# A change to a kernel

A Trainium2 kernel in raw Bass for eight cores. Each change is traced through the code before it is run; then its result is given, and at the end why.

## The inputs

From the reference program:

~~~python
D_MODEL = 1024
BATCH = 16
SEQ = 2048
DEPTH = 1
DEC_BATCH = 16
DEC_SEQ = 32
PAST_LEN = 2048
CHUNK = 64
N_RET_HEADS = 4
RET_QK_DIM = D_MODEL // N_RET_HEADS
RET_V_DIM = 2 * RET_QK_DIM
RET_QK_WIDTH = N_RET_HEADS * RET_QK_DIM
RET_V_WIDTH = N_RET_HEADS * RET_V_DIM
CONV_WIDTH = D_MODEL
CONV_K = 3
FFN_CONV_K = 3
D_FF = 2816
ROPE_BASE = 10000.0
LN_EPS = 1e-5
ALPHA = (2.0 * DEPTH) ** 0.25
BETA = (8.0 * DEPTH) ** -0.25
SPLIT_SIZES = (RET_QK_WIDTH, RET_QK_WIDTH, RET_V_WIDTH, RET_V_WIDTH,
               CONV_WIDTH, CONV_WIDTH, CONV_WIDTH, D_MODEL, D_MODEL)
SPLIT_POINTS = tuple(int(s) for s in np.cumsum(SPLIT_SIZES)[:-1])
N_IN = int(sum(SPLIT_SIZES))
def setup_inputs(seed: int = 0) -> dict:
    key = jax.random.key(seed)
    ks = jax.random.split(key, 32)
    def nrm(k, shape, s):
        return jax.random.normal(k, shape, jnp.float32) * s
    D = D_MODEL
    col_scale = jnp.concatenate([
        jnp.ones((2 * RET_QK_WIDTH,), jnp.float32),
        jnp.full((RET_V_WIDTH,), BETA, jnp.float32),
        jnp.ones((N_IN - 2 * RET_QK_WIDTH - RET_V_WIDTH,), jnp.float32)])
    return {
        "x_prompt": nrm(ks[0], (BATCH, SEQ, D), 1.0),
        "x_sample": nrm(ks[1], (DEC_BATCH, DEC_SEQ, D), 1.0),
        "c_prompt": nrm(ks[2], (BATCH, D), 1.0),
        "c_sample": nrm(ks[3], (DEC_BATCH, D), 1.0),
        "state_retention": nrm(ks[4], (DEPTH, DEC_BATCH, N_RET_HEADS, RET_QK_DIM, RET_V_DIM), 0.1),
        "state_shortconv": nrm(ks[5], (DEPTH, DEC_BATCH, CONV_K - 1, CONV_WIDTH), 1.0),
        "state_ffn_conv": nrm(ks[6], (DEPTH, DEC_BATCH, FFN_CONV_K - 1, D_FF), 1.0),
        "ln_in_g": 1.0 + nrm(ks[7], (D,), 0.01),
        "ln_in_b": nrm(ks[8], (D,), 0.01),
        "w_mod": nrm(ks[9], (DEPTH, D, 6 * D), 0.5 * D ** -0.5),
        "b_mod": nrm(ks[10], (DEPTH, 6 * D), 0.01),
        "w_in": nrm(ks[11], (DEPTH, D, N_IN), D ** -0.5) * col_scale,
        "w_o_ret": nrm(ks[12], (DEPTH, RET_V_WIDTH, D), BETA * RET_V_WIDTH ** -0.5),
        "conv_w": nrm(ks[13], (DEPTH, CONV_K, CONV_WIDTH), CONV_K ** -0.5),
        "conv_b": nrm(ks[14], (DEPTH, CONV_WIDTH), 0.01),
        "w_o_conv": nrm(ks[15], (DEPTH, CONV_WIDTH, D), BETA * CONV_WIDTH ** -0.5),
        "w_out": nrm(ks[16], (DEPTH, D, D), BETA * D ** -0.5),
        "b_out": nrm(ks[17], (DEPTH, D), 0.01),
        "ln1_g": 1.0 + nrm(ks[18], (DEPTH, D), 0.01),
        "ln1_b": nrm(ks[19], (DEPTH, D), 0.01),
        "w_up": nrm(ks[20], (DEPTH, D, 2 * D_FF), D ** -0.5),
        "ffn_conv_w": nrm(ks[21], (DEPTH, FFN_CONV_K, D_FF), FFN_CONV_K ** -0.5),
        "ffn_conv_b": nrm(ks[22], (DEPTH, D_FF), 0.01),
        "w_down": nrm(ks[23], (DEPTH, D_FF, D), BETA * D_FF ** -0.5),
        "b_down": nrm(ks[24], (DEPTH, D), 0.01),
        "ln2_g": 1.0 + nrm(ks[25], (DEPTH, D), 0.01),
        "ln2_b": nrm(ks[26], (DEPTH, D), 0.01),
    }
~~~

## The kernel

This version passes the check below. Parts that the changes do not touch are left out, as marked.

~~~python
import numpy as np
import ml_dtypes
from contextlib import ExitStack
import concourse.bass as bass
import concourse.mybir as mybir
from concourse.bass_utils import run_bass_kernel_spmd
F32 = mybir.dt.float32
BF16 = mybir.dt.bfloat16
I32 = mybir.dt.int32
AF = mybir.ActivationFunctionType
ALU = mybir.AluOpType
D = 1024
H = 4
DK = 256
DV = 512
DFF = 2816
NFF = 22
SEQ = 2048
DEC_SEQ = 32
PAST = 2048
LN_EPS = 1e-5
ALPHA = 2.0 ** 0.25
NS = 6
NS0 = 10
GAMMA = [1.0 - 2.0 ** (-5.0 - h) for h in range(H)]
# ... lines 26 to 49 left out
class Pass:
    def __init__(self, idx, smp, seq, st):
        self.idx, self.smp, self.seq, self.st = idx, smp, seq, st
        if not smp:
# ... lines 54 to 71 left out
        self.rb = [(si, ib, o + ib * self.n, slot) for si, (o, L, slot) in enumerate(self.segs) for ib in range(L // self.n)]
        self.nb = len(self.blocks)
    def segs_in(self, tok0, nb):
        return [(max(o, tok0), min(o + L, tok0 + nb), slot) for (o, L, slot) in self.segs
                if max(o, tok0) < min(o + L, tok0 + nb)]
    def half(self, i):
        k = len(self.rb) // 2
        return range(i * k, (i + 1) * k)
    def score(self, rb):
        return rb if self.smp else [0, 4, 7, 9][rb]
PROMPT = [Pass(4 * q + s, False, q, s) for q in range(2) for s in range(4)]
SMP = Pass(8, True, 0, 0)
NP = len(PROMPT)
# ... lines 85 to 90 left out
        for at, new in ((("OT", 3), [("AL", P, 0)]), (("DY", 0), [("AL", P, 1)]), (("DG", 2), [("AL", P, 2)]), (("DY", 1), [("AL", P, 3)]),
                        (("DY", 2), [("AS", P, 0), ("AS", P, 1)]), (("DY", 3), [("AS", P, 2), ("AS", P, 3), ("AR", P, 0)]),
                        (("DY", 4), [("AN", P, 0)]), (("DG", 6), [("AT", P, 0), ("AH", P, 0), ("AN", P, 1)]),
                        (("DY", 5), [("AT", P, 1), ("AH", P, 1), ("AN", P, 2)]), (("DG", 7), [("AT", P, 2), ("AH", P, 2), ("AN", P, 3)]),
                        (("DY", 6), [("AT", P, 3), ("AH", P, 3)])):
            gaps[at] = gaps.get(at, []) + new
    return gaps
def head_tasks(P, ahead):
    before = PROMPT[P.idx - 1]
    out = [] if ahead else [("Q", P, 0), ("V", P, (0, 0)), ("V", P, (0, 1)), ("SG", P, (0, 0)), ("SG", P, (0, 1)), ("Q", P, 1),
                            ("V", P, (1, 0)), ("V", P, (1, 1))]
    out += [("SG", P, (1, 0)), ("SG", P, (1, 1)), ("C", P, 0), ("R1", P, 0), ("C", P, 1), ("YS", before, 0), ("YS", before, 1),
            ("R2", P, 0), ("V", P, (2, 0)), ("V", P, (2, 1)), ("YS", before, 2), ("YS", before, 3), ("ON", P, 0), ("C", P, 2),
            ("OT", P, 0), ("R1", P, 1), ("SG", P, (2, 0)), ("SG", P, (2, 1)), ("YR", before, (0, 4)), ("C", P, 3),
            ("R2", P, 1), ("Q", P, 2), ("ON", P, 1), ("V", P, (3, 0)), ("V", P, (3, 1)), ("OT", P, 1), ("Q", P, 3),
            ("SG", P, (3, 0)), ("SG", P, (3, 1)), ("R1", P, 2), ("C", P, 4), ("R2", P, 2), ("C", P, 5), ("ON", P, 2), ("C", P, 6),
            ("OT", P, 2), ("R1", P, 3), ("R2", P, 3), ("C", P, 7)]
    return out
def first_pass():
    P, nxt = PROMPT[0], PROMPT[1]
    both = [P, SMP]
    order = []
    for X in (SMP, P):
        order += [("AS", X, b) for b in range(X.nb)] + [("AR", X, 0)]
    for X in (SMP, P):
# ... lines 116 to 126 left out
    for kind, a in heads:
        if kind in ("M", "MA", "ROW"):
# ... lines 129 to 172 left out
def task_order():
    order = first_pass()
    for P in PROMPT[1:]:
# ... lines 176 to 183 left out
        for kind, a in gates:
# ... lines 185 to 210 left out
    P = PROMPT[-1]
# ... lines 212 to 214 left out
ORDER = task_order()
def panel_uses():
    uses, number, last = [], {}, []
    for i, (kind, P, a) in enumerate(ORDER):
        for key in panels_used(kind, a):
            at = (0 if P.smp else P.idx, key)
            if at not in number:
                number[at] = len(uses)
                uses.append(key)
                last.append(i)
            last[number[at]] = i
    return uses, number, last
USES, USE_NO, LAST_TASK = panel_uses()
FIRST_USE = {}
for _u, _key in enumerate(USES):
    FIRST_USE.setdefault(_key, _u)
FIRSTS = [u for u, key in enumerate(USES) if FIRST_USE[key] == u]
PANELS = [USES[u] for u in FIRSTS if USES[u][0] != "mod"]
PANEL_NO = {key: i for i, key in enumerate(PANELS)}
NPAN = len(PANELS)
def first(u):
    return FIRST_USE[USES[u]] == u
def kept(u):
    return first(u) and USES[u][0] != "mod"
def ring_slots():
    slot, before, owner = [], [], {}
    for u in range(len(USES)):
        free = range(NS0) if u < len(FIRSTS) - 18 else range(NS)
        s = min(free, key=lambda i: (owner.get(i, -1), i))
        slot.append(s)
        before.append(owner.get(s))
        owner[s] = u
    return slot, before
SLOT, BEFORE = ring_slots()
def slots_given_back():
    ptr, at_start, given = 0, [], []
    while BEFORE[ptr] is None:
        at_start.append(ptr)
        ptr += 1
    for i in range(len(ORDER)):
        now = []
        while ptr < len(USES) and LAST_TASK[BEFORE[ptr]] <= i:
            now.append(ptr)
            ptr += 1
        given.append(now)
    return at_start, given
AT_START, NEXT_USES = slots_given_back()
class Steps:
    def __init__(self, by, known):
        self.by, self.known, self.n, self.over = by, known, 0, {}
    def step(self, *names):
        self.n += self.by
        for name in names:
            self.over[name] = self.n
        return self.by
    def at(self, *name):
        return self.known[name] if self.known else 1
    def has(self, *name):
        return name in self.known
class Banks:
    def __init__(self):
        self.turn, self.held, self.bank, self.tile_in = 0, set(), {}, {}
    def take(self, tile, hold):
        while self.turn % 8 in self.held:
            self.turn += 1
        b = self.turn % 8
        self.turn += 1
        if hold:
            self.held.add(b)
        before = self.tile_in.get(b)
        self.bank[tile], self.tile_in[b] = b, tile
        return b, before
    def let_go(self, tile):
        self.held.discard(self.bank[tile])
def build_program():
    known = {}
    for _ in range(2):
        nc, known = emit_program(known)
    return nc
def emit_program(known):
    nc = bass.Bass("TRN2", target_bir_lowering=False, dynamic_dma_scratch_size=1024)
    def din(name, shape, dt=F32):
        return nc.dram_tensor(name, list(shape), dt, kind="ExternalInput").ap()
    def dout(name, shape, dt=F32):
        return nc.dram_tensor(name, list(shape), dt, kind="ExternalOutput").ap()
# ... lines 300 to 320 left out
    wbf = nc.dram_tensor("wbf", [NPAN, 128, 2048], BF16, kind="Internal").ap()
    grow = nc.dram_tensor("grow", [2, 4, 2, D], F32, kind="Internal").ap()
# ... lines 323 to 328 left out
    with es:
        def sb(name, shape, dt=F32):
            return es.enter_context(nc.sbuf_tensor(name, list(shape), dt))
# ... lines 332 to 348 left out
        onb = sb("onb", [128, 4, DV], BF16)
# ... lines 350 to 372 left out
        epst = sb("epst", [128, 4, H])
# ... lines 374 to 378 left out
        rowt = sb("rowt", [64, 128])
        st6 = sb("st6", [128, 4, 6, 2, 6])
        mv = sb("mv", [128, 4, 6, 2])
        rsq = sb("rsq", [128, 3, 4])
        rsqi = sb("rsqi", [128, 4], I32)
        rsA = sb("rsA", [128, 5, 2])
        rsH = sb("rsH", [128, 2, 6, 2])
        rsE = sb("rsE", [128, 5, 2])
        rsY = sb("rsY", [128, 5, 2])
        psb = [es.enter_context(nc.psum_tensor(f"ps{i}", [128, 512], F32)) for i in range(8)]
# ... lines 389 to 403 left out
        def ring(u):
            return ring6[:, SLOT[u], :] if SLOT[u] < NS else ring4[:, SLOT[u] - NS, :]
        def xrows(P, b):
            return xas[:64, :] if P.smp else xa[:, P.par, b, :]
        def hTv(P):
            return hs if P.smp else hT[:, P.par, :, :]
        def qkv(P, a, which, e):
            return qs[:, a % 2, which, e, :] if P.smp else qk[:, a % 2, which, e, :]
        def vv(P, a, rb):
            return vs[:P.n, a % 2, rb, :] if P.smp else vsb[:, a % 2, rb, :]
        def sgv(P, a):
            return sgs[:, a % 2, :, :] if P.smp else sgb[:, a % 2, :, :]
        def smv(P, i):
            return smTs[:P.n, i, :] if P.smp else smT[:, i, :]
        def ktv(P, rb):
            return ktoks[:P.n, rb, :] if P.smp else ktok[:, rb, :]
        def onv(P, rb):
            return onbs[:P.n, rb, :] if P.smp else onb[:, rb, :]
        def gatedv(P):
            return gateds if P.smp else gatedT
        def bgcv(P):
            return bgcs if P.smp else bgc
        def mergedv(P):
            return mergeds if P.smp else mergedT
        def actv(P):
            return acts if P.smp else actT
        def tv(P, i):
            return tmps[:, i, :] if P.smp else tmp[:, i, :]
        def stv(P, which, b):
            return (4 if P.smp else b), which
        def Sv(P, a, si):
            return S_s[a % 2][:, si, :, :] if P.smp else S_p[:, a, :, :]
        def gaterow(P, br, cols):
            return ptm2[:64, 1, cols] if P.smp else seqrow[:, br, 0, cols]
        def addrow(P, br):
            return ptm2[:64, 0, :] if P.smp else seqrow[:, br, 1, :]
        def sem(name):
            return es.enter_context(nc.semaphore(name))
        pe_done, act_done, dve_done, pool_done = sem("pe_done"), sem("act_done"), sem("dve_done"), sem("pool_done")
# ... lines 443 to 457 left out
        def bank(*tile):
            return psb[banks.bank[tile]]
        def uses_of_slot(u):
            return [v for v in range(u + 1) if SLOT[v] == SLOT[u]]
        def ring_loads(u):
            return 16 * len([v for v in uses_of_slot(u) if not first(v)])
        def kept_stores(u):
            return 16 * len([v for v in uses_of_slot(u) if kept(v)])
        def cast_loads(u):
            return 16 * len([v for v in uses_of_slot(u) if first(v)])
# ... lines 468 to 492 left out
            def load_state(a):
                for si in range(2):
                    sp.dma_start(out=S_s[a % 2][:, si, :, :], in_=sret[si, a].rearrange("e p v -> p e v")).then_inc(ss_in[a % 2], 16)
# ... lines 496 to 578 left out
        def tensor_program(t):
            def open_bank(*tile, hold=False):
                b, before = banks.take(tile, hold)
                if before is not None:
                    if not known or dve.has("free", *before):
                        t.wait_ge(dve_done, dve.at("free", *before))
                    else:
                        t.wait_ge(act_done, act.at("free", *before))
                return psb[b]
            def panel(P, *key):
                u = USE_NO[(0 if P.smp else P.idx, key)]
                if first(u):
                    t.wait_ge(cast_in[SLOT[u]], cast_loads(u))
                else:
                    t.wait_ge(ring_in[SLOT[u]], ring_loads(u))
                return ring(u), ("pan", u)
            t.wait_ge(early_in, 16 * 4)
            for kind, P, a in ORDER:
# ... lines 597 to 673 left out
                elif kind == "R2":
                    t.wait_ge(act_done, act.at("v", p, a, len(P.rb) - 1))
                    if not P.zero:
                        t.wait_ge(act_done, act.at("Sbf", p, a, len(P.segs) - 1))
                    for rb, (si, ib, t0, slot) in enumerate(P.rb):
                        ps = open_bank("o", p, a, rb, hold=True)
# ... lines 680 to 687 left out
                        i.then_inc(pe_done, pe.step(("o", p, a, rb)))
                    t.wait_ge(dve_done, dve.at("ktok", p, a, len(P.rb) - 1))
                    for si in range(len(P.segs)):
                        rbs = [rb for rb, x in enumerate(P.rb) if x[0] == si]
# ... lines 692 to 700 left out
                elif kind == "OT":
                    for rb, (si, ib, t0, slot) in enumerate(P.rb):
                        if rb % 2 == 0:
                            pt = open_bank("ot", p, a, rb // 2)[:].bitcast(BF16)
                        t.wait_ge(act_done, act.at("onb", p, a, rb))
                        for d in range(4):
                            o0 = (2 * d + rb % 2) * n
# ... lines 708 to 726 left out
                elif kind == "DY":
# ... lines 728 to 735 left out
                    ps = open_bank("yr", p, a)
                    t.wait_ge(dve_done, dve.at("gated", p, 3, len(P.rb) - 1))
                    for kc in range(16):
                        i = t.matmul(ps[:, 0:T], lhsT=wor[:, kc * 128:(kc + 1) * 128], rhs=gatedv(P)[:, kc, 0:T],
# ... lines 740 to 793 left out
        def scalar_program(s):
            def gelu(P, f):
                s.wait_ge(dve_done, dve.at("aconv", P.idx, f))
                y = tv(P, f % 4)[:, 0:P.T]
                s.activation(out=y, in_=y, func=AF.Gelu).then_inc(act_done, act.step(("gelu", P.idx, f)))
            for kind, P, a in ORDER:
                p, T, n = P.idx, P.T, P.n
# ... lines 801 to 806 left out
                elif kind in ("AN", "EN"):
                    which = int(kind == "EN")
                    nb, x = P.blocks[a][1], xrows(P, a)
                    sl = 4 if P.smp else a
                    rs = rsE if which else rsA
                    before = xnb_before[(p, which, a)]
                    s.wait_ge(dve_done, dve.at("rs", which, p, a))
                    if before:
                        s.wait_ge(pe_done, pe.at("hT", *before))
                    s.activation(out=xnb[:nb, :], in_=x, func=AF.Identity, bias=rs[:nb, sl, 1:2], scale=rs[:nb, sl, 0:1]) \
                        .then_inc(act_done, act.step(("xnb", p, which, a)))
                elif kind in ("AT", "ET"):
# ... lines 819 to 823 left out
                    s.activation(out=x, in_=x, func=AF.Identity, bias=rs[:nb, sl, 1:2], scale=rs[:nb, sl, 0:1]) \
                        .then_inc(act_done, act.step(("xn", p, which, a)))
                elif kind == "V":
                    a, half = a
                    if a >= 2:
                        s.wait_ge(pe_done, pe.at("kv", p, a - 2, len(P.segs) - 1, 1))
                    elif p and not P.smp:
                        s.wait_ge(pe_done, pe.at("kv", p - 1, a + 2, 0, 1))
# ... lines 832 to 835 left out
                elif kind == "SG":
                    a, j2 = a
                    if a >= 2:
                        s.wait_ge(dve_done, dve.at("gated", p, a - 2, len(P.rb) - 1))
                    elif p and not P.smp:
                        s.wait_ge(dve_done, dve.at("gated", p - 1, a + 2, 3))
# ... lines 842 to 860 left out
                                s.wait_ge(pe_done, pe.at("o", p - 2, a + 2, 3))
                        s.copy(out=Sbf[:, si if P.smp else a % 2, :, :], in_=Sv(P, a, si)).then_inc(act_done, act.step(("Sbf", p, a, si)))
                elif kind == "ON":
                    s.wait_ge(dve_done, dve.at("rsH", p, a))
                    if a:
                        s.wait_ge(pe_done, pe.at("ot", p, a - 1, len(P.rb) - 1))
                    elif p and not P.smp:
                        s.wait_ge(pe_done, pe.at("ot", p - 1, 3, 3))
                    for rb in range(len(P.rb)):
                        sl = 4 + rb if P.smp else rb
                        s.activation(out=onv(P, rb), in_=bank("o", p, a, rb)[:n, :], func=AF.Identity,
                                     bias=rsH[:n, a % 2, sl, 1:2], scale=rsH[:n, a % 2, sl, 0:1]) \
                            .then_inc(act_done, act.step(("free", "o", p, a, rb), ("onb", p, a, rb)))
                elif kind == "C":
                    u, y = tv(P, 2 * (a % 2)), tv(P, 2 * (a % 2) + 1)
# ... lines 876 to 918 left out
        for kind, P, a in ORDER:
            if kind in ("AN", "EN"):
                key = (P.idx, int(kind == "EN"), a)
                xnb_before[key], last = last, key
        def vector_program(v):
            def rsqrt(n, k, mean, var, eps, rs, *names):
                xe, yy, tt, ti = rsq[:n, 0, 0:k], rsq[:n, 1, 0:k], rsq[:n, 2, 0:k], rsqi[:n, 0:k]
                v.wait_ge(dve_done, dve.n)
                if isinstance(eps, float):
                    v.tensor_scalar(out=xe, in0=var, scalar1=eps, scalar2=None, op0=ALU.add).then_inc(dve_done, dve.step())
                else:
                    v.tensor_tensor(out=xe, in0=var, in1=eps, op=ALU.add).then_inc(dve_done, dve.step())
                v.wait_ge(dve_done, dve.n)
                v.tensor_scalar(out=ti, in0=xe.bitcast(I32), scalar1=1, scalar2=None, op0=ALU.arith_shift_right).then_inc(dve_done, dve.step())
                v.wait_ge(dve_done, dve.n)
                v.tensor_scalar(out=yy.bitcast(I32), in0=ti, scalar1=-1.0, scalar2=1597463007.0, op0=ALU.mult, op1=ALU.add) \
                    .then_inc(dve_done, dve.step())
                for it in range(3):
                    v.wait_ge(dve_done, dve.n)
                    v.tensor_tensor(out=tt, in0=yy, in1=yy, op=ALU.mult).then_inc(dve_done, dve.step())
                    v.wait_ge(dve_done, dve.n)
                    v.scalar_tensor_tensor(out=tt, in0=tt, scalar=-0.5, in1=xe, op0=ALU.mult, op1=ALU.mult).then_inc(dve_done, dve.step())
                    v.wait_ge(dve_done, dve.n)
                    v.scalar_tensor_tensor(out=yy if it < 2 else rs[:n, 0:k, 0], in0=tt, scalar=1.5, in1=yy, op0=ALU.add, op1=ALU.mult) \
                        .then_inc(dve_done, dve.step())
                v.wait_ge(dve_done, dve.n)
                v.scalar_tensor_tensor(out=rs[:n, 0:k, 1], in0=mean, scalar=-1.0, in1=rs[:n, 0:k, 0], op0=ALU.mult, op1=ALU.mult) \
                    .then_inc(dve_done, dve.step(*names))
            def row_stats(P, which, b):
                nb, x, sl = P.blocks[b][1], xrows(P, b), 4 if P.smp else b
                for i in range(2):
                    v.bn_stats(out=st6[:nb, which, sl, i, :], in_=x[:, i * 512:(i + 1) * 512]).then_inc(dve_done, dve.step())
                v.wait_ge(dve_done, dve.n)
                v.bn_aggr(out=mv[:nb, which, sl, :], in_=st6[:nb, which, sl, :, :].rearrange("p a b -> p (a b)")) \
                    .then_inc(dve_done, dve.step(("stats", which, P.idx, b)))
            def row_rsqrt(P, which, b0, k, rs):
                nb, sl = P.blocks[b0][1], 4 if P.smp else b0
                rsqrt(nb, k, mv[:nb, which, sl:sl + k, 0], mv[:nb, which, sl:sl + k, 1], LN_EPS, rs[:, sl:sl + k, :],
                      *[("rs", which, P.idx, b0 + i) for i in range(k)])
            def gated_up(P, f):
                v.wait_ge(act_done, act.at("gelu", P.idx, f))
                v.wait_ge(pe_done, pe.at("fg", P.idx, f))
                v.tensor_tensor(out=actv(P)[:, f, 0:P.T], in0=tv(P, f % 4)[:, 0:P.T], in1=bank("fg", P.idx, f)[:, 0:P.T], op=ALU.mult) \
                    .then_inc(dve_done, dve.step(("actT", P.idx, f), ("free", "fg", P.idx, f)))
            v.wait_ge(early_in, 16 * 4)
            v.tensor_copy(out=cTb[:], in_=cTt[:]).then_inc(dve_done, dve.step(("cTb",)))
            for kind, P, a in ORDER:
# ... lines 966 to 968 left out
                    v.tensor_tensor(out=modfm[:, 2 * a:2 * a + 2, :], in0=bank("mod", a)[:, 0:8].rearrange("p (a b) -> p a b", b=4),
                                    in1=bmt[:, 2 * a:2 * a + 2].unsqueeze(2).broadcast_to([128, 2, 4]), op=ALU.add) \
                        .then_inc(dve_done, dve.step(("free", "mod", a), ("modfm", a)))
                elif kind == "MA":
# ... lines 973 to 982 left out
                    v.tensor_tensor(out=mA[:, 2 * a + 1, :, :], in0=mA[:, 2 * a + 1, :, :], in1=modfm[:, shi * 8:(shi + 1) * 8, :],
                                    op=ALU.add).then_inc(dve_done, dve.step(("mA", a)))
                    if a == 0:
                        v.wait_ge(const_in, 16 * 8)
# ... lines 987 to 1002 left out
                elif kind == "AS":
                    if P.smp:
                        v.wait_ge(xs_in, 16)
                    else:
                        v.wait_ge(x_in[P.par][a], 16 * (p // 2 + 1))
                        if p:
                            v.wait_ge(dve_done, dve.at("rs", 0, p - 1, a))
                    row_stats(P, 0, a)
                elif kind == "AR":
                    if p and not P.smp:
                        v.wait_ge(act_done, act.at("xn", p - 1, 0, 3))
                    row_rsqrt(P, 0, 0, P.nb, rsA)
                elif kind in ("AH", "EH"):
                    which = int(kind == "EH")
                    tok0, nb = P.blocks[a]
                    if a == 0:
                        v.wait_ge(dve_done, dve.at("mA", which))
# ... lines 1020 to 1025 left out
                    for c in range(8):
                        for (a0, a1, slot) in P.segs_in(tok0, nb):
                            v.tensor_scalar(out=hTv(P)[:, c, a0:a1], in0=pt[:, c * 128 + a0 - tok0:c * 128 + a1 - tok0],
                                            scalar1=mA[:, 2 * which, c, slot:slot + 1], scalar2=mA[:, 2 * which + 1, c, slot:slot + 1],
                                            op0=ALU.mult, op1=ALU.add).then_inc(dve_done, dve.step(("free", "hT", p, which, a), ("hT", p, which, a)))
                elif kind == "Q":
                    cos, sin = (ropes if P.smp else rope)[:, 0, 0:T], (ropes if P.smp else rope)[:, 1, 0:T]
# ... lines 1033 to 1035 left out
                    for which in range(2):
                        v.wait_ge(pe_done, pe.at("qk", p, a, which, 0))
                        if which == 0:
                            if a >= 2:
                                v.wait_ge(pe_done, pe.at("o", p, a - 2, len(P.rb) - 1))
                            elif p and not P.smp:
                                v.wait_ge(pe_done, pe.at("o", p - 1, a + 2, 3))
# ... lines 1043 to 1052 left out
                        v.wait_ge(dve_done, dve.n)
                        v.tensor_tensor(out=qkv(P, a, which, 1), in0=t1, in1=t2, op=ALU.add).then_inc(dve_done, dve.step(("qk", p, a, which)))
                elif kind == "R1":
                    if a:
                        v.wait_ge(pe_done, pe.at("kv", p, a - 1, len(P.segs) - 1, 1))
                    elif p and not P.smp:
                        v.wait_ge(pe_done, pe.at("kv", p - 1, 3, 0, 1))
# ... lines 1060 to 1076 left out
                elif kind == "R2":
                    nrb, sl = len(P.rb), 4 if P.smp else 0
                    if a:
                        v.wait_ge(dve_done, dve.at("rsH", p, a - 1))
                    elif p and not P.smp:
                        v.wait_ge(dve_done, dve.at("rsH", p - 1, 3))
                    for rb in range(nrb):
                        v.wait_ge(pe_done, pe.at("o", p, a, rb))
                        v.bn_stats(out=st6[:n, 1, sl + rb, 0, :], in_=bank("o", p, a, rb)[:n, :]).then_inc(dve_done, dve.step())
                    for si in range(len(P.segs)):
                        if not P.zero:
# ... lines 1088 to 1097 left out
                                    .then_inc(dve_done, dve.step(("free", "kv", p, a, si, e), ("S", p, a, si, e)))
                    v.wait_ge(dve_done, dve.n)
                    for rb in range(nrb):
                        v.bn_aggr(out=mv[:n, 1, sl + rb, :], in_=st6[:n, 1, sl + rb, 0, :]).then_inc(dve_done, dve.step())
                    if a >= 2:
                        v.wait_ge(act_done, act.at("onb", p, a - 2, nrb - 1))
                    elif p and not P.smp:
                        v.wait_ge(act_done, act.at("onb", p - 1, a + 2, 3))
                    eps = epst[:n, 0:1, a].broadcast_to([n, nrb]) if P.smp else epst[:, 0:nrb, a]
                    rsqrt(n, nrb, mv[:n, 1, sl:sl + nrb, 0], mv[:n, 1, sl:sl + nrb, 1], eps, rsH[:, a % 2, sl:sl + nrb, :], ("rsH", p, a))
                elif kind == "OT":
                    v.wait_ge(act_done, act.at("sg", p, a))
                    for rb in range(0, len(P.rb), 2):
                        v.wait_ge(pe_done, pe.at("ot", p, a, rb + 1))
                        t0, pt = rb * n, bank("ot", p, a, rb // 2)[:].bitcast(BF16)[:, 0:8 * n]
# ... lines 1113 to 1115 left out
                elif kind == "C":
# ... lines 1117 to 1123 left out
                    for k in (1, 0):
                        for si, (o, L, slot) in enumerate(P.segs):
# ... lines 1126 to 1130 left out
                            v.scalar_tensor_tensor(out=y[:, o:o + L], in0=u[:, u0 - 2 + k:u0 - 2 + k + L], scalar=cwt[:, a, k:k + 1],
                                                   in1=y[:, o:o + L], op0=ALU.mult, op1=ALU.add).then_inc(dve_done, dve.step())
                    v.wait_ge(pe_done, pe.at("bg", p, a))
                    v.wait_ge(dve_done, dve.n)
# ... lines 1135 to 1143 left out
                elif kind == "E":
# ... lines 1145 to 1152 left out
                    for ch in range(2):
# ... lines 1154 to 1162 left out
                        v.wait_ge(dve_done, dve.n)
                        v.tensor_tensor(out=x, in0=x, in1=tm, op=ALU.add).then_inc(dve_done, dve.step(("mix", p, a, ch)))
                elif kind == "ES":
                    v.wait_ge(dve_done, dve.at("mix", p, a, 1))
                    if p and not P.smp:
                        v.wait_ge(dve_done, dve.at("rs", 1, p - 1, a))
                    row_stats(P, 2, a)
                elif kind == "ER":
                    if p and not P.smp:
                        v.wait_ge(act_done, act.at("xn", p - 1, 1, 3))
                    k, sl = min(P.nb, 2), 4 if P.smp else a
                    nb = P.blocks[a][1]
                    rsqrt(nb, k, mv[:nb, 2, sl:sl + k, 0], mv[:nb, 2, sl:sl + k, 1], LN_EPS, rsE[:, sl:sl + k, :],
                          *[("rs", 1, p, a + i) for i in range(k)])
                elif kind == "F":
                    f, y, fa = a, tv(P, a % 4), bank("fa", p, a)
                    for k in (1, 0):
# ... lines 1180 to 1212 left out
                elif kind == "GL":
                    x = xrows(P, a)
                    v.wait_ge(pool_done, pool.at("ffn", p, 0, a))
                    v.wait_ge(dve_done, dve.at("y", p - 1, a))
                    v.bn_stats(out=st6[:, 3, a, 0, :], in_=x[:, 0:512]).then_inc(dve_done, dve.step())
                    v.wait_ge(pe_done, pe.at("ffn", p, 1, a))
                    v.tensor_tensor(out=tmp[:, a, 0:512], in0=bank("ffn", p, 1, a)[:, :], in1=gaterow(P, 1, slice(512, 1024)),
                                    op=ALU.mult).then_inc(dve_done, dve.step(("free", "ffn", p, 1, a)))
                    v.wait_ge(dve_done, dve.n)
                    v.tensor_tensor(out=x[:, 512:1024], in0=x[:, 512:1024], in1=tmp[:, a, 0:512], op=ALU.add).then_inc(dve_done, dve.step())
                    v.wait_ge(dve_done, dve.n)
                    v.bn_stats(out=st6[:, 3, a, 1, :], in_=x[:, 512:1024]).then_inc(dve_done, dve.step())
                    v.wait_ge(dve_done, dve.n)
                    v.bn_aggr(out=mv[:, 3, a, :], in_=st6[:, 3, a, :, :].rearrange("p a b -> p (a b)")).then_inc(dve_done, dve.step())
                elif kind == "YS":
                    v.wait_ge(pool_done, pool.at("ffn", p, 1, a))
                    if p and not P.smp:
                        v.wait_ge(dve_done, dve.at("y", p - 1, a))
                    row_stats(P, 3, a)
                elif kind == "YR":
                    b0, k = a
                    nb, sl = P.blocks[0][1], 4 if P.smp else b0
                    rsqrt(nb, k, mv[:nb, 3, sl:sl + k, 0], mv[:nb, 3, sl:sl + k, 1], LN_EPS, rsY[:, sl:sl + k, :],
                          *[("rsY", p, b0 + i) for i in range(k)])
                elif kind == "YN":
                    nb, x, sl = P.blocks[a][1], xrows(P, a), 4 if P.smp else a
                    v.wait_ge(ptm2_in, 16)
                    v.wait_ge(dve_done, dve.at("rsY", p, a))
                    v.scalar_tensor_tensor(out=x, in0=x, scalar=mv[:nb, 3, sl, 0:1], in1=ptm2[:nb, 0, :], op0=ALU.subtract, op1=ALU.mult) \
                        .then_inc(dve_done, dve.step())
                    v.wait_ge(dve_done, dve.n)
# ... lines 1244 to 1246 left out
        for kind, P, a in ORDER:
# ... lines 1248 to 1252 left out
        def gpsimd_program(q):
            def cast_panel(u):
                key = USES[u]
                if BEFORE[u] is not None:
                    q.wait_ge(pe_done, pe.at("pan", BEFORE[u]))
                    if kept(BEFORE[u]):
                        q.wait_ge(wbf_out[SLOT[u]], kept_stores(BEFORE[u]))
                q.dma_start(out=ring(u), in_=wmod[key[1]] if key[0] == "mod" else wpan[PANEL_NO[key]]) \
                    .then_inc(cast_in[SLOT[u]], 16)
            for u in AT_START:
                cast_panel(u)
            q.memset(uh[:, 0:2, :, :], 0.0).then_inc(pool_done, pool.step())
            q.memset(ah[:, 0:2, :, :], 0.0).then_inc(pool_done, pool.step())
            q.wait_ge(const_in, 16 * 8)
            q.wait_ge(hist_in, 32)
            for (kind, P, a), uses in zip(ORDER, NEXT_USES):
                p, T, n = P.idx, P.T, P.n
                if kind != "C":
                    for u in uses:
                        if first(u):
                            cast_panel(u)
                if kind == "X":
                    which, b = a
                    x = xrows(P, b)
                    nb = P.blocks[b][1]
                    q.wait_ge(act_done, act.at("xn", p, which, b))
                    if P.smp:
                        q.wait_ge(srow_in[0], 32 * (which + 1))
# ... lines 1281 to 1285 left out
                    q.wait_ge(pool_done, pool.n)
                    q.tensor_tensor(out=x, in0=x, in1=addrow(P, which), op=ALU.add).then_inc(pool_done, pool.step(("xb", p, which, b)))
                elif kind == "C":
                    u = tv(P, 2 * (a % 2))
# ... lines 1290 to 1310 left out
                elif kind == "FH" and not P.zero:
                    for si, (o, L, slot) in enumerate(P.segs):
# ... lines 1313 to 1318 left out
                        q.wait_ge(pool_done, pool.n)
                        q.tensor_tensor(out=cc[:, :, 0], in0=cc[:, :, 0], in1=corr1[:], op=ALU.add).then_inc(pool_done, pool.step(("corr", p)))
                elif kind == "F" and not P.zero:
                    for si, (o, L, slot) in enumerate(P.segs):
# ... lines 1323 to 1327 left out
                elif kind == "GO":
                    for b, (tok0, nb) in enumerate(P.blocks):
                        xc = xrows(P, b)[:, a * 512:(a + 1) * 512]
                        q.wait_ge(pool_done, pool.at("xb", p, 1, b))
                        q.wait_ge(dve_done, dve.at("ffn", p, a, b))
                        q.tensor_tensor(out=xc, in0=xc, in1=tmp[:nb, b, 0:512], op=ALU.add).then_inc(pool_done, pool.step(("ffn", p, a, b)))
                if kind == "C":
                    for u in uses:
# ... lines 1336 to 1344 left out
def _lhs_panel(W, cols):
    sub = W[:, cols]
    return np.ascontiguousarray(sub.reshape(8, 128, 256).transpose(1, 0, 2).reshape(128, 2048))
def _rhs_panel(W, kcs, cols):
    out = np.zeros((128, 4, 512), np.float32)
    for i, kc in enumerate(kcs):
        out[:, i, :] = W[kc * 128:(kc + 1) * 128, cols]
    return out.reshape(128, 2048)
# ... lines 1353 to 1399 left out
    def tab(pos):
        ang = (pos.astype(np.float32)[None, :] * inv_freq[:, None]).astype(np.float32)
        a64 = ang.astype(np.float64)
        return np.stack([np.cos(a64), np.sin(a64)], axis=1).astype(np.float32)
# ... lines 1404 to 1424 left out
_CACHE = {}
def kernel(x_prompt, x_sample, c_prompt, c_sample, state_retention, state_shortconv, state_ffn_conv,
# ... lines 1427 to 1462 left out
    R = res.results
    y_prompt = np.concatenate([r["yp"] for r in R], axis=0)
    y_sample = np.concatenate([r["ys"].reshape(2, DEC_SEQ, D) for r in R], axis=0)
    def ret_state(lo):
        outs = []
        for r in R:
            a = r["rs_o"][lo:lo + 2]
            outs.append(a.transpose(0, 1, 3, 2, 4).reshape(2, H, DK, DV))
        return np.concatenate(outs, axis=0)[None]
    def hist_state(name, lo, nch):
        outs = []
        for r in R:
            a = r[name][lo:lo + 2]
            outs.append(a.transpose(0, 3, 2, 1).reshape(2, 2, nch * 128))
        return np.concatenate(outs, axis=0)[None]
# ... lines 1478 to 1483 left out
~~~

## The check

Each version is built for the chip and then run in the instruction-level simulator with its race detector on. The run must end, and the outputs must be finite and agree with the reference within bounds. A version can fail by a data race, a semaphore race, a deadlock, NaN or inf, wrong values, a read of memory that it has not written, or a refusal by the build. The simulator fills memory that was never written with NaN and refuses most reads of bytes that still belong to an earlier tile.

## Change 1, to the kernel above

~~~diff
--- before.py
+++ after.py
@@ -379,8 +379,7 @@
         rowt = sb("rowt", [64, 128])
         st6 = sb("st6", [128, 4, 6, 2, 6])
         mv = sb("mv", [128, 4, 6, 2])
-        rsq = sb("rsq", [128, 3, 4])
-        rsqi = sb("rsqi", [128, 4], I32)
+        rsq = sb("rsq", [128, 4])
         rsA = sb("rsA", [128, 5, 2])
         rsH = sb("rsH", [128, 2, 6, 2])
         rsE = sb("rsE", [128, 5, 2])
@@ -810,7 +809,7 @@
                     sl = 4 if P.smp else a
                     rs = rsE if which else rsA
                     before = xnb_before[(p, which, a)]
-                    s.wait_ge(dve_done, dve.at("rs", which, p, a))
+                    s.wait_ge(pool_done, pool.at("rs", which, p, a))
                     if before:
                         s.wait_ge(pe_done, pe.at("hT", *before))
                     s.activation(out=xnb[:nb, :], in_=x, func=AF.Identity, bias=rs[:nb, sl, 1:2], scale=rs[:nb, sl, 0:1]) \
@@ -861,7 +860,7 @@
                                 s.wait_ge(pe_done, pe.at("o", p - 2, a + 2, 3))
                         s.copy(out=Sbf[:, si if P.smp else a % 2, :, :], in_=Sv(P, a, si)).then_inc(act_done, act.step(("Sbf", p, a, si)))
                 elif kind == "ON":
-                    s.wait_ge(dve_done, dve.at("rsH", p, a))
+                    s.wait_ge(pool_done, pool.at("rsH", p, a))
                     if a:
                         s.wait_ge(pe_done, pe.at("ot", p, a - 1, len(P.rb) - 1))
                     elif p and not P.smp:
@@ -921,29 +920,6 @@
                 key = (P.idx, int(kind == "EN"), a)
                 xnb_before[key], last = last, key
         def vector_program(v):
-            def rsqrt(n, k, mean, var, eps, rs, *names):
-                xe, yy, tt, ti = rsq[:n, 0, 0:k], rsq[:n, 1, 0:k], rsq[:n, 2, 0:k], rsqi[:n, 0:k]
-                v.wait_ge(dve_done, dve.n)
-                if isinstance(eps, float):
-                    v.tensor_scalar(out=xe, in0=var, scalar1=eps, scalar2=None, op0=ALU.add).then_inc(dve_done, dve.step())
-                else:
-                    v.tensor_tensor(out=xe, in0=var, in1=eps, op=ALU.add).then_inc(dve_done, dve.step())
-                v.wait_ge(dve_done, dve.n)
-                v.tensor_scalar(out=ti, in0=xe.bitcast(I32), scalar1=1, scalar2=None, op0=ALU.arith_shift_right).then_inc(dve_done, dve.step())
-                v.wait_ge(dve_done, dve.n)
-                v.tensor_scalar(out=yy.bitcast(I32), in0=ti, scalar1=-1.0, scalar2=1597463007.0, op0=ALU.mult, op1=ALU.add) \
-                    .then_inc(dve_done, dve.step())
-                for it in range(3):
-                    v.wait_ge(dve_done, dve.n)
-                    v.tensor_tensor(out=tt, in0=yy, in1=yy, op=ALU.mult).then_inc(dve_done, dve.step())
-                    v.wait_ge(dve_done, dve.n)
-                    v.scalar_tensor_tensor(out=tt, in0=tt, scalar=-0.5, in1=xe, op0=ALU.mult, op1=ALU.mult).then_inc(dve_done, dve.step())
-                    v.wait_ge(dve_done, dve.n)
-                    v.scalar_tensor_tensor(out=yy if it < 2 else rs[:n, 0:k, 0], in0=tt, scalar=1.5, in1=yy, op0=ALU.add, op1=ALU.mult) \
-                        .then_inc(dve_done, dve.step())
-                v.wait_ge(dve_done, dve.n)
-                v.scalar_tensor_tensor(out=rs[:n, 0:k, 1], in0=mean, scalar=-1.0, in1=rs[:n, 0:k, 0], op0=ALU.mult, op1=ALU.mult) \
-                    .then_inc(dve_done, dve.step(*names))
             def row_stats(P, which, b):
                 nb, x, sl = P.blocks[b][1], xrows(P, b), 4 if P.smp else b
                 for i in range(2):
@@ -951,10 +927,6 @@
                 v.wait_ge(dve_done, dve.n)
                 v.bn_aggr(out=mv[:nb, which, sl, :], in_=st6[:nb, which, sl, :, :].rearrange("p a b -> p (a b)")) \
                     .then_inc(dve_done, dve.step(("stats", which, P.idx, b)))
-            def row_rsqrt(P, which, b0, k, rs):
-                nb, sl = P.blocks[b0][1], 4 if P.smp else b0
-                rsqrt(nb, k, mv[:nb, which, sl:sl + k, 0], mv[:nb, which, sl:sl + k, 1], LN_EPS, rs[:, sl:sl + k, :],
-                      *[("rs", which, P.idx, b0 + i) for i in range(k)])
             def gated_up(P, f):
                 v.wait_ge(act_done, act.at("gelu", P.idx, f))
                 v.wait_ge(pe_done, pe.at("fg", P.idx, f))
@@ -1006,12 +978,8 @@
                     else:
                         v.wait_ge(x_in[P.par][a], 16 * (p // 2 + 1))
                         if p:
-                            v.wait_ge(dve_done, dve.at("rs", 0, p - 1, a))
+                            v.wait_ge(pool_done, pool.at("rs", 0, p - 1, a))
                     row_stats(P, 0, a)
-                elif kind == "AR":
-                    if p and not P.smp:
-                        v.wait_ge(act_done, act.at("xn", p - 1, 0, 3))
-                    row_rsqrt(P, 0, 0, P.nb, rsA)
                 elif kind in ("AH", "EH"):
                     which = int(kind == "EH")
                     tok0, nb = P.blocks[a]
@@ -1077,9 +1045,9 @@
                 elif kind == "R2":
                     nrb, sl = len(P.rb), 4 if P.smp else 0
                     if a:
-                        v.wait_ge(dve_done, dve.at("rsH", p, a - 1))
+                        v.wait_ge(pool_done, pool.at("rsH", p, a - 1))
                     elif p and not P.smp:
-                        v.wait_ge(dve_done, dve.at("rsH", p - 1, 3))
+                        v.wait_ge(pool_done, pool.at("rsH", p - 1, 3))
                     for rb in range(nrb):
                         v.wait_ge(pe_done, pe.at("o", p, a, rb))
                         v.bn_stats(out=st6[:n, 1, sl + rb, 0, :], in_=bank("o", p, a, rb)[:n, :]).then_inc(dve_done, dve.step())
@@ -1098,13 +1066,7 @@
                                     .then_inc(dve_done, dve.step(("free", "kv", p, a, si, e), ("S", p, a, si, e)))
                     v.wait_ge(dve_done, dve.n)
                     for rb in range(nrb):
-                        v.bn_aggr(out=mv[:n, 1, sl + rb, :], in_=st6[:n, 1, sl + rb, 0, :]).then_inc(dve_done, dve.step())
-                    if a >= 2:
-                        v.wait_ge(act_done, act.at("onb", p, a - 2, nrb - 1))
-                    elif p and not P.smp:
-                        v.wait_ge(act_done, act.at("onb", p - 1, a + 2, 3))
-                    eps = epst[:n, 0:1, a].broadcast_to([n, nrb]) if P.smp else epst[:, 0:nrb, a]
-                    rsqrt(n, nrb, mv[:n, 1, sl:sl + nrb, 0], mv[:n, 1, sl:sl + nrb, 1], eps, rsH[:, a % 2, sl:sl + nrb, :], ("rsH", p, a))
+                        v.bn_aggr(out=mv[:n, 1, sl + rb, :], in_=st6[:n, 1, sl + rb, 0, :]).then_inc(dve_done, dve.step(("head", p, a)))
                 elif kind == "OT":
                     v.wait_ge(act_done, act.at("sg", p, a))
                     for rb in range(0, len(P.rb), 2):
@@ -1165,15 +1127,8 @@
                 elif kind == "ES":
                     v.wait_ge(dve_done, dve.at("mix", p, a, 1))
                     if p and not P.smp:
-                        v.wait_ge(dve_done, dve.at("rs", 1, p - 1, a))
+                        v.wait_ge(pool_done, pool.at("rs", 1, p - 1, a))
                     row_stats(P, 2, a)
-                elif kind == "ER":
-                    if p and not P.smp:
-                        v.wait_ge(act_done, act.at("xn", p - 1, 1, 3))
-                    k, sl = min(P.nb, 2), 4 if P.smp else a
-                    nb = P.blocks[a][1]
-                    rsqrt(nb, k, mv[:nb, 2, sl:sl + k, 0], mv[:nb, 2, sl:sl + k, 1], LN_EPS, rsE[:, sl:sl + k, :],
-                          *[("rs", 1, p, a + i) for i in range(k)])
                 elif kind == "F":
                     f, y, fa = a, tv(P, a % 4), bank("fa", p, a)
                     for k in (1, 0):
@@ -1223,21 +1178,16 @@
                     v.wait_ge(dve_done, dve.n)
                     v.bn_stats(out=st6[:, 3, a, 1, :], in_=x[:, 512:1024]).then_inc(dve_done, dve.step())
                     v.wait_ge(dve_done, dve.n)
-                    v.bn_aggr(out=mv[:, 3, a, :], in_=st6[:, 3, a, :, :].rearrange("p a b -> p (a b)")).then_inc(dve_done, dve.step())
+                    v.bn_aggr(out=mv[:, 3, a, :], in_=st6[:, 3, a, :, :].rearrange("p a b -> p (a b)")).then_inc(dve_done, dve.step(("stats", 3, p, a)))
                 elif kind == "YS":
                     v.wait_ge(pool_done, pool.at("ffn", p, 1, a))
                     if p and not P.smp:
                         v.wait_ge(dve_done, dve.at("y", p - 1, a))
                     row_stats(P, 3, a)
-                elif kind == "YR":
-                    b0, k = a
-                    nb, sl = P.blocks[0][1], 4 if P.smp else b0
-                    rsqrt(nb, k, mv[:nb, 3, sl:sl + k, 0], mv[:nb, 3, sl:sl + k, 1], LN_EPS, rsY[:, sl:sl + k, :],
-                          *[("rsY", p, b0 + i) for i in range(k)])
                 elif kind == "YN":
                     nb, x, sl = P.blocks[a][1], xrows(P, a), 4 if P.smp else a
                     v.wait_ge(ptm2_in, 16)
-                    v.wait_ge(dve_done, dve.at("rsY", p, a))
+                    v.wait_ge(pool_done, pool.at("rsY", p, a))
                     v.scalar_tensor_tensor(out=x, in0=x, scalar=mv[:nb, 3, sl, 0:1], in1=ptm2[:nb, 0, :], op0=ALU.subtract, op1=ALU.mult) \
                         .then_inc(dve_done, dve.step())
                     v.wait_ge(dve_done, dve.n)
@@ -1259,6 +1209,18 @@
                         q.wait_ge(wbf_out[SLOT[u]], kept_stores(BEFORE[u]))
                 q.dma_start(out=ring(u), in_=wmod[key[1]] if key[0] == "mod" else wpan[PANEL_NO[key]]) \
                     .then_inc(cast_in[SLOT[u]], 16)
+            def offset(mean, rs, *names):
+                q.wait_ge(pool_done, pool.n)
+                q.scalar_tensor_tensor(out=rs[..., 1], in0=mean, scalar=-1.0, in1=rs[..., 0], op0=ALU.mult, op1=ALU.mult) \
+                    .then_inc(pool_done, pool.step(*names))
+            def row_rsqrt(P, which, b0, k, rs):
+                nb, sl = P.blocks[b0][1], 4 if P.smp else b0
+                for i in range(k):
+                    q.wait_ge(dve_done, dve.at("stats", which, P.idx, b0 + i))
+                q.tensor_scalar(out=rs[:nb, sl:sl + k, 0], in0=mv[:nb, which, sl:sl + k, 1], scalar1=LN_EPS, scalar2=-0.5, op0=ALU.add, op1=ALU.pow) \
+                    .then_inc(pool_done, pool.step(*[("rsY", P.idx, b0 + i) for i in range(k) if which == 3]))
+                if which < 3:
+                    offset(mv[:nb, which, sl:sl + k, 0], rs[:nb, sl:sl + k, :], *[("rs", which // 2, P.idx, b0 + i) for i in range(k)])
             for u in AT_START:
                 cast_panel(u)
             q.memset(uh[:, 0:2, :, :], 0.0).then_inc(pool_done, pool.step())
@@ -1271,7 +1233,34 @@
                     for u in uses:
                         if first(u):
                             cast_panel(u)
-                if kind == "X":
+                if kind == "AR":
+                    if p and not P.smp:
+                        q.wait_ge(act_done, act.at("xn", p - 1, 0, 3))
+                    row_rsqrt(P, 0, 0, P.nb, rsA)
+                elif kind == "ER":
+                    if p and not P.smp:
+                        q.wait_ge(act_done, act.at("xn", p - 1, 1, 3))
+                    row_rsqrt(P, 2, a, min(P.nb, 2), rsE)
+                elif kind == "YR":
+                    if p and not P.smp:
+                        q.wait_ge(dve_done, dve.at("y", p - 1, 3))
+                    row_rsqrt(P, 3, *a, rsY)
+                elif kind == "R2":
+                    nrb, sl = len(P.rb), 4 if P.smp else 0
+                    rsr = slice(sl, sl + nrb)
+                    q.wait_ge(dve_done, dve.at("head", p, a))
+                    eps = epst[:n, 0:1, a].broadcast_to([n, nrb]) if P.smp else epst[:, 0:nrb, a]
+                    q.wait_ge(pool_done, pool.n)
+                    q.tensor_tensor(out=rsq[:n, 0:nrb], in0=mv[:n, 1, rsr, 1], in1=eps, op=ALU.add).then_inc(pool_done, pool.step())
+                    if a >= 2:
+                        q.wait_ge(act_done, act.at("onb", p, a - 2, nrb - 1))
+                    elif p and not P.smp:
+                        q.wait_ge(act_done, act.at("onb", p - 1, a + 2, 3))
+                    q.wait_ge(pool_done, pool.n)
+                    q.tensor_scalar(out=rsH[:n, a % 2, rsr, 0], in0=rsq[:n, 0:nrb], scalar1=-0.5, scalar2=None, op0=ALU.pow) \
+                        .then_inc(pool_done, pool.step())
+                    offset(mv[:n, 1, rsr, 0], rsH[:n, a % 2, rsr, :], ("rsH", p, a))
+                elif kind == "X":
                     which, b = a
                     x = xrows(P, b)
                     nb = P.blocks[b][1]
~~~

### Trace

1. The hunks in order.
   - Tiles: `rsq` shrinks from `[128, 3, 4]` to `[128, 4]`; `rsqi` goes.
   - Scalar `AN`/`EN` and `ON`: the waits for `rs` and `rsH` move from `dve_done` to `pool_done`.
   - Vector: `rsqrt`, `row_rsqrt` and the branches `AR`, `ER`, `YR` go.
   - Vector `AS`, `ES`, `R2`, `YN`: their `rs`, `rsH`, `rsY` waits move to `pool_done`.
   - Vector `R2`: the tail goes, and `bn_aggr` records `("head", p, a)`. `GL` records `("stats", 3, p, a)`.
   - GpSimd: new `offset`, `row_rsqrt` and branches `AR`, `ER`, `YR`, `R2`; `X` becomes an `elif`.

2. Names. Does every moved wait find its name in the Pool table?
   - `row_rsqrt` with `which` 0 gives `("rs", 0, p, b)`, and with `which` 2 gives `("rs", 2 // 2 = 1, p, b)`. These match `pool.at("rs", which, p, a)` in `AN`/`EN` and the waits of `AS` and `ES`.
   - With `which` 3 only the pow instruction records `("rsY", p, b)`, which `YN` reads.
   - `R2` records `("rsH", p, a)` on the last `offset`.
   - The Pool side reads `("stats", which, p, b)`. `row_stats` records it for 0, 2 and 3, and the `GL` path, which bypasses `row_stats`, now records it too.
   - `head` is recorded by each `bn_aggr`; `over` keeps the last count, so the wait covers all `nrb`.
   - Lines of the scalar and sync programs are left out; no printed line still asks `dve` for a removed name.

3. Layer norm 0, `rsA`, pass 0. `AS` runs for b = 0..3, then Pool `AR` waits for four `stats`. It writes `rsA[:, 0:4, 0]`, then `offset` waits for `pool.n` and writes `rsA[:, 0:4, 1]` from `mv[:, 0, 0:4, 0]`. `AN` waits for the count of that second instruction, so both columns are there.
   - Pass 1: does `AS` overwrite `mv[:, 0, a]` while Pool still reads it? `v.wait_ge(pool_done, pool.at("rs", 0, p - 1, a))` names the `offset`, the last reader.
   - Does `AR` overwrite `rsA` under the scalar engine? `q.wait_ge(act_done, act.at("xn", p - 1, 0, 3))` comes before both writes. The same holds for pass 7.
   - The sample pass uses column 4 alone and is skipped by the guards, so nothing is shared.

4. Layer norm 1, `rsE`. `ER` with a = 0 covers blocks 0 and 1, with a = 2 blocks 2 and 3; `min(P.nb, 2)` is 1 for the sample pass. `ES` of the next pass waits for `("rs", 1, p - 1, a)`, recorded per block. The reuse of `rsE` waits for `xn` of (p - 1, 1, 3). The old tail ran in order on Vector after both `ES`, so `ER` lies after them in `ORDER`.

5. `rsY`. The removed code let Vector's own waits on `dve_done` protect `rsY` from the next pass. Is that lost when Pool writes? The new branch has `q.wait_ge(dve_done, dve.at("y", p - 1, 3))`, and `YN` of the last block follows the earlier ones on Vector. The sample and pass 0 need no such wait, having different columns. For `mv[:, 3, ...]`, `YS` and `GL` wait for `y` of (p - 1, a), which comes after that block's `YN` has waited for `rsY`, the pow that read the variance. Pool never reads that mean, and `YN` reads it on Vector. This pair closes.

6. `R2`, pass 1, a = 0. Vector waits for `pool.at("rsH", 0, 3)` before it touches `st6` and `mv[:, 1, 0:4]`; that count is the last Pool reader. Then four `bn_aggr` give `head`. Pool adds eps into `rsq[:, 0:4]`, waits for `onb` of (0, 2, 3), takes the pow into `rsH[:, 0, 0:4, 0]`, then the offset into column 1.
   - a = 1 waits for `onb` of (0, 3, 3); a = 2 for `onb` of (1, 0, 3); a = 3 for (1, 1, 3). These are the last readers of each `a % 2` half.
   - `rsq` is now Pool's only: `q.wait_ge(pool_done, pool.n)` stands before the add, between add and pow, and before the offset. The Trainium skill's GPSIMD page says consecutive Pool instructions are no barrier between cores; here every read takes the same partitions, and a wait stands there anyway.
   - The sample pass uses columns from 4 in `mv` and `rsH`, whose size is 6.

7. First read of `epst`. Whoever loads it, Vector waits for `early_in` at its start and for `const_in` in `MA`; Pool waits for `const_in` before the loop and then for `head`, which follows Vector's waits. No later wait of Vector is missing on Pool from the printed lines.

8. Deadlock. Pool now blocks in `R2` until `head`. Could a panel cast behind it be what the tensor engine needs to reach that `R2`?
   - Casts for an earlier tensor task j are given at a task index at most j, because a slot is freed by a use at or before that point. In the new branches the casts come before the arithmetic, since `kind != "C"`.
   - `head` needs `o` of the same `R2`, which needs tasks no later than it. In the printed head list `("R2", P, 0)` comes before `("ON", P, 0)`, and `ON` alone waits for `rsH`.
   - `AR`, `ER` and `YR` wait for statistics of earlier tasks and for `xn` or `y` of the pass before. All point backwards in `ORDER`. Pool `X` and `GO` wait for results of their own or earlier tasks. The new edges make no cycle.
   - At the start Pool first waits for `const_in` and `hist_in`. The issuers are in left-out lines, so that edge is not judged.

9. Semaphores. All new increments are by 1 from Pool on `pool_done`, with counts from the same `Steps`, so both emission rounds agree. No second engine adds to it.

10. Values. `(var + 1e-5) ^ -0.5` has a positive base since a variance is not negative, so no NaN. Newton's third step was already close to the exact root, so the pow agrees within rounding. `offset` gives `-mean * rs`, as the removed line did. For `which` 3 column 1 is not written; the printed `YN` uses the mean directly, and part of `YN` is left out.

11. Operand legality. All operands, `mv`, `rsq`, `rsA`, `rsH`, `rsE`, `rsY` and `epst`, are SBUF, so the rule that GpSimd cannot touch PSUM is kept; `bn_stats` on the held `o` banks stays on Vector. `rs[..., 1]` on `[nb, k, 2]` gives `[nb, k]`, equal to the mean's shape. All start at partition 0 and are float32. What remains is whether Pool accepts `pow` and an immediate-scalar `scalar_tensor_tensor`: no printed Pool line has either, and the Trainium skill does not say. This stays open.

12. Space shrinks: `rsq` loses 32 bytes and `rsqi` 16 bytes per partition.

13. Weighing. No unordered access, no missing name and no cycle was found. The riskiest new reuse is `rsY`, whose protection by Vector's own waits went away; it is closed by `q.wait_ge(dve_done, dve.at("y", p - 1, 3))`. The residual risk is a refusal of the two Pool operations by the build. The forecast is a pass.

Verdict before the run: it passes the check (chance of passing: 66 in 100).

### Result

The version was refused by the build.

~~~text
AssertionError: tensor_scalar on nc.gpsimd: op0=add and op1=pow must each be one of bypass, add, subtract, mult, max, min, is_equal, is_gt, is_ge, is_le, is_lt, the Pool engine's TENSOR_SCALAR op set (neuron-cc: NCC_IXCG966 "Instruction engine check failed (Pool)"; a bit-vector op pair is a Vector-engine-only form there, NCC_IBIR766). not_equal and the bit-vector ops run on nc.vector.tensor_scalar; divide, pow, mod and abs_max on neither engine's tensor_scalar
  line 292, in build_program: nc, known = emit_program(known)
  line 1331, in emit_program: block.gpsimd(gpsimd_program)
  line 1239, in gpsimd_program: row_rsqrt(P, 0, 0, P.nb, rsA)
  line 1220, in row_rsqrt: q.tensor_scalar(out=rs[:nb, sl:sl + k, 0], in0=mv[:nb, which, sl:sl + k, 1], scalar1=LN_EPS, scalar2=-0.5, op0=ALU.add, op1=ALU.pow) \
~~~

## Trying a fix

Step 11 left open whether Pool accepts `pow`; for `tensor_scalar` the message answers no. Its op0=add, op1=pow come from `row_rsqrt`, reached at the first `AR`. The `pow` in `R2` is the same slip. A repair must build the root from Pool's add and mult, without shift. Newton's steps need a seed and three scratch rows.

~~~diff
--- before.py
+++ after.py
@@ -380,5 +380,5 @@
         st6 = sb("st6", [128, 4, 6, 2, 6])
         mv = sb("mv", [128, 4, 6, 2])
-        rsq = sb("rsq", [128, 4])
+        rsq = sb("rsq", [128, 3, 4])
         rsA = sb("rsA", [128, 5, 2])
         rsH = sb("rsH", [128, 2, 6, 2])
@@ -1212,12 +1212,31 @@
             def offset(mean, rs, *names):
                 q.wait_ge(pool_done, pool.n)
-                q.scalar_tensor_tensor(out=rs[..., 1], in0=mean, scalar=-1.0, in1=rs[..., 0], op0=ALU.mult, op1=ALU.mult) \
+                q.tensor_tensor(out=rs[..., 1], in0=mean, in1=rs[..., 0], op=ALU.mult).then_inc(pool_done, pool.step())
+                q.wait_ge(pool_done, pool.n)
+                q.tensor_scalar(out=rs[..., 1], in0=rs[..., 1], scalar1=-1.0, scalar2=None, op0=ALU.mult) \
                     .then_inc(pool_done, pool.step(*names))
+            def newton(n, k, out, *names):
+                xe, yy, tt = rsq[:n, 0, 0:k], rsq[:n, 1, 0:k], rsq[:n, 2, 0:k]
+                q.wait_ge(pool_done, pool.n)
+                q.tensor_scalar(out=yy.bitcast(I32), in0=xe.bitcast(I32), scalar1=-0.5, scalar2=1597463007.0, op0=ALU.mult, op1=ALU.add) \
+                    .then_inc(pool_done, pool.step())
+                for it in range(3):
+                    q.wait_ge(pool_done, pool.n)
+                    q.tensor_tensor(out=tt, in0=yy, in1=yy, op=ALU.mult).then_inc(pool_done, pool.step())
+                    q.wait_ge(pool_done, pool.n)
+                    q.tensor_tensor(out=tt, in0=tt, in1=xe, op=ALU.mult).then_inc(pool_done, pool.step())
+                    q.wait_ge(pool_done, pool.n)
+                    q.tensor_scalar(out=tt, in0=tt, scalar1=-0.5, scalar2=1.5, op0=ALU.mult, op1=ALU.add).then_inc(pool_done, pool.step())
+                    q.wait_ge(pool_done, pool.n)
+                    q.tensor_tensor(out=yy if it < 2 else out, in0=tt, in1=yy, op=ALU.mult) \
+                        .then_inc(pool_done, pool.step(*(names if it == 2 else ())))
             def row_rsqrt(P, which, b0, k, rs):
                 nb, sl = P.blocks[b0][1], 4 if P.smp else b0
                 for i in range(k):
                     q.wait_ge(dve_done, dve.at("stats", which, P.idx, b0 + i))
-                q.tensor_scalar(out=rs[:nb, sl:sl + k, 0], in0=mv[:nb, which, sl:sl + k, 1], scalar1=LN_EPS, scalar2=-0.5, op0=ALU.add, op1=ALU.pow) \
-                    .then_inc(pool_done, pool.step(*[("rsY", P.idx, b0 + i) for i in range(k) if which == 3]))
+                q.wait_ge(pool_done, pool.n)
+                q.tensor_scalar(out=rsq[:nb, 0, 0:k], in0=mv[:nb, which, sl:sl + k, 1], scalar1=LN_EPS, scalar2=None, op0=ALU.add) \
+                    .then_inc(pool_done, pool.step())
+                newton(nb, k, rs[:nb, sl:sl + k, 0], *[("rsY", P.idx, b0 + i) for i in range(k) if which == 3])
                 if which < 3:
                     offset(mv[:nb, which, sl:sl + k, 0], rs[:nb, sl:sl + k, :], *[("rs", which // 2, P.idx, b0 + i) for i in range(k)])
@@ -1252,12 +1271,10 @@
                     eps = epst[:n, 0:1, a].broadcast_to([n, nrb]) if P.smp else epst[:, 0:nrb, a]
                     q.wait_ge(pool_done, pool.n)
-                    q.tensor_tensor(out=rsq[:n, 0:nrb], in0=mv[:n, 1, rsr, 1], in1=eps, op=ALU.add).then_inc(pool_done, pool.step())
+                    q.tensor_tensor(out=rsq[:n, 0, 0:nrb], in0=mv[:n, 1, rsr, 1], in1=eps, op=ALU.add).then_inc(pool_done, pool.step())
                     if a >= 2:
                         q.wait_ge(act_done, act.at("onb", p, a - 2, nrb - 1))
                     elif p and not P.smp:
                         q.wait_ge(act_done, act.at("onb", p - 1, a + 2, 3))
-                    q.wait_ge(pool_done, pool.n)
-                    q.tensor_scalar(out=rsH[:n, a % 2, rsr, 0], in0=rsq[:n, 0:nrb], scalar1=-0.5, scalar2=None, op0=ALU.pow) \
-                        .then_inc(pool_done, pool.step())
+                    newton(n, nrb, rsH[:n, a % 2, rsr, 0])
                     offset(mv[:n, 1, rsr, 0], rsH[:n, a % 2, rsr, :], ("rsH", p, a))
                 elif kind == "X":
~~~

Pool now runs only add and mult, in `tensor_scalar` and `tensor_tensor`; waits on `pool_done` order each use of the scratch. The seed takes minus half the int32 bit value, so no shift is needed, and three Newton steps absorb its rounding. `rsq` returns to 48 bytes, no more than before the change. New risks are Pool's int32 seed and a left-out wait that asks Vector for a moved name. These weigh less than the printed evidence for a pass. Chance of passing: 77 in 100.

The patched version passed the check.

The run confirms the patched version in the check, int32 seed included; it was not run on a chip. The patch cures the fault for the check and keeps the root on Pool, but gives up its single power instruction for a seed and Newton steps. "A repair must build the root from Pool's add and mult" is too strong: the message bars `pow` from `tensor_scalar` and lists no ops for `tensor_tensor`. Replacing `scalar_tensor_tensor` was not tested alone.

## Why change 1 failed

The rule comes from the build's message: each op of a Pool `tensor_scalar` has to be in that engine's set, and `pow` is in neither engine's. Before the change nothing depended on it, because `rsqrt` ran on Vector and took the root from a shift, multiplies and adds; the shift would not be open to Pool's form either.

On a chip. The build refuses this version, so no program exists and nothing reaches a chip.

The trace in hindsight. Step 11 reached the deciding instruction and left it open: "What remains is whether Pool accepts `pow` and an immediate-scalar `scalar_tensor_tensor`". Step 13 then called this "residual risk" and forecast a pass; an unverified operand form on every normalisation deserved more weight. The printed code gave a hint: the removed `rsqrt` spent a shift, a magic constant and three Newton rounds, odd if one `pow` instruction were open to its engine, and no printed Pool line used `pow` or `scalar_tensor_tensor`.

Step 8 says `ON` "alone" waits for `rsH`; Vector's `R2` waits for the previous head's `rsH` too, still a backward edge. Step 10 argues a positive base from `1e-5` alone; in `R2` the term added is `epst`, whose values are not in the printed lines, so that part was not shown.

To carry over. When arithmetic moves to Pool, check each instruction form with its ops against what that engine's form accepts: `pow` is refused in `tensor_scalar`, and a shift would be too, while add and mult pass. A form that no passing line uses on that engine is a main risk, not a residual one.
